# A change to a kernel

A Trainium2 kernel in raw Bass. Each change is traced through the code before it is run; then its result is given, and at the end why.

## The inputs

From the reference program:

~~~python
D_MODEL = 1024
BATCH = 1
SEQ = 256
DEPTH = 2
CHUNK = 64
Q_BLOCK = 128
RMS_EPS = 1e-6
LN_EPS = 1e-5
ROPE_THETA = 500000.0
ROPE_FRACTION = 4
DIFF_HEADS = D_MODEL // 256
DIFF_HEAD_DIM = 64
DIFF_WIDTH = DIFF_HEADS * 2 * DIFF_HEAD_DIM
CONV_CHANNELS = D_MODEL - DIFF_WIDTH
CONV_WIDTH = 31
SSM_CHANNELS = D_MODEL // 4
SSM_GROUP = 16
SSM_GROUPS = SSM_CHANNELS // SSM_GROUP
SSM_STATE = 64
DT_MIN = 1e-3
DT_MAX = 1e-1
MLA_V_DIM = 128
MLA_HEADS = (D_MODEL - SSM_CHANNELS) // MLA_V_DIM
MLA_NOPE_DIM = 128
MLA_ROPE_DIM = 64
MLA_Q_RANK = D_MODEL // 4
MLA_KV_RANK = D_MODEL // 8
MLA_ROPE_THETA = 10000.0
D_FF = -(-8 * D_MODEL // (3 * 256)) * 256
EVEN_IN = 3 * DIFF_WIDTH + 2 * CONV_CHANNELS
ODD_IN = SSM_CHANNELS + MLA_Q_RANK + MLA_KV_RANK + MLA_ROPE_DIM
GRID_W = 64
CTX_LEN = 256
HEAD_DIM = 64
NA_HEADS = 8
NA_WIN_H = 8
NA_WIN_W = 16
GQA_Q_HEADS = 8
GQA_KV_HEADS = 2
GQA_REP = GQA_Q_HEADS // GQA_KV_HEADS
NA_WIDTH = NA_HEADS * HEAD_DIM
EPS = 1e-6
def setup_inputs(seed=0):
    out = dict(first_inputs(seed))
    for name, value in second_inputs(seed + 1).items():
        if name != "x":
            out[name + "_2"] = value
    return out
def setup_inputs(seed=0):
    import zlib
    import numpy as np
    out = dict(_drawn_inputs(seed))
    spreads = {}
    factors = {'l0_mix_post': 2.814,
     'l0_subln': 3.302,
     'l0_conv_ln_g': 3.852,
     'l0_conv_ln_b': 3.678,
     'l0_ffn_pre': 3.1,
     'l0_ffn_post': 4.4,
     'l1_mix_pre': 4.204,
     'l1_mix_post': 5.059,
     'l1_a_re': 8.0,
     'l1_a_im': 2.829,
     'l1_log_dt': 3.027,
     'l1_b_re': 4.218,
     'l1_b_im': 3.778,
     'l1_c_re': 3.853,
     'l1_c_im': 4.103,
     'l1_b_glu': 8.0,
     'l1_q_norm': 8.0,
     'l1_kv_norm': 5.542,
     'l1_ffn_pre': 4.02,
     'l1_ffn_post': 6.093,
     'b_mod_2': 5.56,
     'norm1_2': 8.0,
     'na_rpb_2': 8.0,
     'q_gain_2': 8.0,
     'k_gain_2': 8.0,
     'norm2_2': 5.361,
     'final_norm_2': 2.82}
    for name, (base, spread) in spreads.items():
        noise = np.random.default_rng([zlib.crc32(name.encode()), seed]).standard_normal(out[name].shape)
        drawn = base * np.exp(spread * noise) if base else spread * noise
        out[name] = __import__('jax').numpy.asarray(drawn.astype(out[name].dtype))
    for name, factor in factors.items():
        out[name] = (out[name] * factor).astype(out[name].dtype)
    return out
~~~

## The kernel

This version passes the check below. Parts that the changes do not touch are left out, as marked.

~~~python
from contextlib import ExitStack
import numpy as np
import concourse.bass as bass
from concourse import mybir
F32 = mybir.dt.float32
F32R = mybir.dt.float32r
I32 = mybir.dt.int32
ALU = mybir.AluOpType
ACT = mybir.ActivationFunctionType
AX_X = mybir.AxisListType.X
P = 128
D = 1024
SEQ = 256
TT = SEQ // P
KD = D // P
FF = -(-8 * D // (3 * 256)) * 256
HALF = 1024
RING = 6
LINE = 24
GU_W = 256
FF_STEPS = FF // GU_W
GU_CH = KD * 2 * GU_W // HALF
# ... lines 23 to 34 left out
HD, NAH, GQH, GKV = 64, 8, 8, 2
RPB_R, RPB_C = 15, 31
CTX, XS = 0, 1
# ... lines 38 to 48 left out
    at, out = 0, {}
# ... lines 50 to 57 left out
    p, first = np.arange(P), np.array(WINDOWS)
# ... lines 59 to 69 left out
    strip, half = np.arange(P)[:, None] // 32, np.arange(48)[None, :] // 24
# ... lines 71 to 137 left out
class Plan:
    def __init__(self):
        self.count, self.tiles, self.order, self.first, self.source = 0, {}, [], {}, {}
# ... lines 141 to 143 left out
    def gemm(self, name, w, widths, at=None, pair=None, halves=1, modulated=(), k_groups=None):
# ... lines 145 to 149 left out
        self.first[name] = self.count
        tiles, col, rows = [], 0, w.shape[0] // P
        for n, width in enumerate(widths):
# ... lines 153 to 165 left out
        self.tiles[name] = tiles
# ... lines 167 to 170 left out
        self.first[name] = self.count
# ... lines 172 to 175 left out
        self.first[name] = self.count
# ... lines 177 to 179 left out
        tile, part = divmod(self.mod_taken[l], KD // 2)
# ... lines 181 to 185 left out
    def split(self, end):
        return end - sum(j < end for j in self.whole)
    def end(self, name):
        at = self.order.index(name) + 1
        return self.first[self.order[at]] if at < len(self.order) else self.count
def build(nc, a, out):
    plan = Plan()
# ... lines 193 to 207 left out
    for s, l in ((CTX, 0), (XS, 0), (CTX, 1), (XS, 1)):
# ... lines 209 to 216 left out
        plan.gemm(f"o_{n}", a["w_o_2"][l], [512] * 2)
        f_in = a["w_ffn_in_2"][l]
        plan.ffn(f"ffn_{n}", f_in[:, 0:FF], f_in[:, FF:2 * FF], a["w_ffn_out_2"][l])
# ... lines 220 to 227 stand in the diff
    norm_no = {n: i for i, n in enumerate(NORMS)}
    RES = ["out0", "ffn0", "out1", "ffn1", "o_c0", "ffn_c0", "o_x0", "ffn_x0", "o_x1", "ffn_x1"]
    res_no = {n: i for i, n in enumerate(RES)}
    GATED = RES[4:]
    gate_no = {n: i for i, n in enumerate(GATED)}
    AHEAD = {"mix_c0": "ffn1", "mix_x0": "ffn_c0", "mix_c1": "ffn_x0"}
    EARLY = [*AHEAD, "mix_x1"]
    UNDIVIDED = {"mix0": None, "ffn0": "out0", "mix1": "ffn0", "ffn1": "out1"}
# ... lines 236 to 241 stand in the diff
    late_end = {n: late_base[n] + LATE_MOD[n][2] for n in LATE_MOD}
    FIRST_LOWS = 6
    STEPS, PRELUDE, LEAD = NAH + GQH, 5, 2
# ... lines 245 to 254 left out
    with ExitStack() as stack:
        def sb(name, shape, dt=F32, st=stack):
            return st.enter_context(nc.sbuf_tensor(name, shape, dt))
        def sem(name):
            return stack.enter_context(nc.semaphore(name))
# ... lines 260 to 263 left out
        mod = sb("mod", [P, 2, 4, 12, 2])
        small = sb("small", [P, 400])
        rdiag = sb("rdiag", [P, TT, P])
# ... lines 267 to 270 left out
        wh = sb("wh", [P, RING, HALF], F32R)
        wl = sb("wl", [P, RING, HALF], F32R)
        X = sb("X", [P, TT, D])
        Y = sb("Y", [P, TT, D])
        xh = sb("xh", [P, KD, SEQ], F32R)
        xl = sb("xl", [P, KD, SEQ], F32R)
        xf = sb("xf", [P, 2, 512])
        gain = sb("gain", [P, D])
# ... lines 279 to 284 left out
        C = extra[:, :].rearrange("p (t d) -> p t d", t=TT)
# ... lines 286 to 370 left out
        bias = view("b2", 2, NAH, 4, 32)
# ... lines 372 to 379 left out
        early = gates[:, 0, :].rearrange("p (t d) -> p t d", t=TT)
# ... lines 381 to 394 left out
        bank = [stack.enter_context(nc.psum_tensor(f"bank{i}", [P, 512], F32)) for i in range(8)]
# ... lines 396 to 400 left out
        gub, gub0 = bank[4:6], bank[0:2]
# ... lines 402 to 411 left out
        ident = C_("ident")
# ... lines 413 to 420 left out
        def words(t):
            return t.bitcast(F32)
# ... lines 423 to 428 left out
        sumsq, std, rstd, sumsq4, spare = scalars(TT), scalars(TT), scalars(TT), scalars(4), scalars(1)
# ... lines 430 to 437 left out
        nscale, csilu = scalars(8), scalars(16)
        dt, mag4, th, th4, th64, kf, cs, fre, fim, t8a, t8b, den = (scalars(8) for _ in range(12))
        ki = scalars(8).bitcast(I32)
        fgain = arena[:, 0:D]
# ... lines 442 to 448 stand in the diff
        tap_set, tap_used, tap_out = sem("tap_set"), sem("tap_used"), sem("tap_out")
        raw_loaded = [sem(f"raw_loaded{i}") for i in range(RING)]
        hi_ready, lo_ready, chunk_used = sem("hi_ready"), sem("lo_ready"), sem("chunk_used")
        const_set = sem("const_set")
        norm_ss, norm_std, norm_xn = sem("norm_ss"), sem("norm_std"), sem("norm_xn")
        norm_tr, norm_col, norm_xt, xt_split = sem("norm_tr"), sem("norm_col"), sem("norm_xt"), sem("xt_split")
        evac, o_rows, res_half = sem("evac"), sem("o_rows"), sem("res_half")
        y_half, res_ss, res_std, res_done = (sem(n) for n in ("y_half", "res_ss", "res_std", "res_done"))
        silu_ready, h_ready, hid_tr, hid_split = sem("silu_ready"), sem("h_ready"), sem("hid_tr"), sem("hid_split")
        dve_step, act_step = sem("dve_step"), sem("act_step")
        c_silu, c_set, disc_a, disc_v, b_bar, b_tr, b_ev = (sem(n) for n in ("c_silu", "c_set", "disc_a", "disc_v", "b_bar", "b_tr", "b_ev"))
        lam_p, lam_e = sem("lam_p"), sem("lam_e")
        mod_row, mod_tr, mod_ready = sem("mod_row"), sem("mod_tr"), sem("mod_ready")
        mod_loaded, mod_acc, mod_added = [sem("mod_loaded0"), sem("mod_loaded1")], sem("mod_acc"), sem("mod_added")
# ... lines 463 to 477 left out
        gate_sig, m_ready, m_tr, m_ev, gate_mm, gate_set, fin_ss, fin_std, fin, fin_half, fin_root, fin_gain, fin_act, end_done = (
            sem(n) for n in ("gate_sig", "m_ready", "m_tr", "m_ev", "gate_mm", "gate_set", "fin_ss", "fin_std", "fin", "fin_half", "fin_root", "fin_gain", "fin_act", "end_done"))
        def pair_of(name, i):
            if name in ("in_c0", "in_x0", "in_x1") and i >= PRELUDE:
                return bank[4], bank[5]
            if name in ("uq", "ukv"):
                return bank[2 * ((i + (name == "ukv")) % 2)], bank[2 * ((i + (name == "ukv")) % 2) + 1]
            p = 2 * ((plan.first_pair[name] + i) % 3)
            return bank[p], bank[p + 1]
        def turn_banks(name):
# ... lines 488 to 495 left out
            job = name.replace("mix_", "in_").replace("mix", "in").replace("m_", "o_")
            return [b for b in bank[0:6] if b not in pair_of(job, 0)]
        mod_rows = rdiag.rearrange("p t c -> p (t c)")
        def window_rows(g, r):
            at = 64 * (r % 2) + WINDOWS[g]
# ... lines 501 to 509 stand in the diff
            def load_x(half, loaded):
                for t in range(TT):
                    sp.dma_start(X[:, t, half], a["x"][t * P:t * P + P, half]).then_inc(loaded, 16)
# ... lines 513 to 515 left out
            def slot_free(j):
                if j >= RING and j - RING in plan.whole:
                    sp.wait_ge(chunk_used, j - RING + 1)
                elif j >= RING:
                    sp.wait_ge(lo_ready, plan.split(j - RING + 1))
                    if j - RING < FIRST_LOWS:
                        sp.wait_ge(lo_first, j - RING + 1)
            def load(j):
                w, k, rows, col, width = plan.source[j]
                slot_free(j)
                dst = raw[:, j % RING, 0:rows * width].rearrange("p (k n) -> p k n", k=rows)
                src = w[k * P:(k + rows) * P, col:col + width].rearrange("(k p) n -> p k n", p=P)
                if rows > 1:
                    h = rows // 2
                    parts = [(dst[:, 0:h], src[:, 0:h]), (dst[:, h:], src[:, h:])]
                else:
                    h = width // 2
                    parts = [(dst[:, :, 0:h], src[:, :, 0:h]), (dst[:, :, h:], src[:, :, h:])]
                if j == 0:
                    sp.dma_start(*parts[0]).then_inc(first_row_in, 16)
                    h = width // 2
                    parts = [(dst[:, 1:, 0:h], src[:, 1:, 0:h]), (dst[:, 1:, h:], src[:, 1:, h:])]
                for d, s in parts:
                    sp.dma_start(d, s).then_inc(raw_loaded[j % RING], 16)
            def load_gu(slot, gate, up, c, col):
                dst = raw[:, slot, :].rearrange("p (k n) -> p k n", k=2)
# ... lines 542 to 688 left out
        def _(act):
            at = [0]
            def hi_until(end):
                for j in range(at[0], min(end, plan.count)):
                    if j in plan.whole:
                        continue
                    s = j % RING
                    n = size(j) if j in plan.source else HALF
                    first = 0
                    if j == 0:
                        first = n // 2
                        act.wait_ge(first_row_in, 16)
                        nc.scalar.activation(wh[:, s, 0:first], raw[:, s, 0:first], ACT.Copy).then_inc(first_row_hi, 1)
                    act.wait_ge(raw_loaded[s], 32 * (j // RING + 1))
                    if j >= RING:
                        act.wait_ge(chunk_used, j - RING + 1)
                    nc.scalar.activation(wh[:, s, first:n], raw[:, s, first:n], ACT.Copy).then_inc(hi_ready, 1)
                at[0] = max(at[0], end)
# ... lines 707 to 709 left out
            def step(ins):
                steps[0] += 1
                ins.then_inc(act_step, 1)
            def settle():
                act.wait_ge(act_step, steps[0])
# ... lines 715 to 718 left out
            def norm_roots(name, src, ready):
                n = norm_no[name]
                prepare_roots()
                for t in range(TT):
                    ready(t)
                    if TT * n + t:
                        act.wait_ge(norm_ss, TT * n + t)
                    nc.scalar.activation(xf.rearrange("p a b -> p (a b)"), src[:, t, :], ACT.Square,
                                         accum_out=sumsq[:, t:t + 1]).then_inc(norm_ss, 1)
# ... lines 728 to 735 stand in the diff
                    act.wait_ge(res_half, g + t + 1)
                    settle()
# ... lines 738 to 752 stand in the diff
                    act.wait_ge(norm_tr, 4 * early_no[name] + pair + 1)
                    for k in (2 * pair, 2 * pair + 1):
                        src = banks[pair][:, 256 * (k % 2):256 * (k % 2) + 256]
                        nc.scalar.activation(src, src, ACT.Identity, scale=scale(k), bias=shift(k)).then_inc(norm_xt, 1)
            def norm_high(name, gains, pairs):
                for pair in pairs:
                    if pair == 3:
                        act.wait_ge(xt_split, split_at[name] + 2)
                    for k in (2 * pair, 2 * pair + 1):
                        act.wait_ge(norm_col, KD * col_no[name] + k + 1)
                        nc.scalar.activation(xh[:, k, :], column(name, k), ACT.Identity, scale=V_(gains, k), bias=zero)\
                          .then_inc(norm_xt, 1)
# ... lines 765 to 814 left out
            def residual_done(name, t):
                act.wait_ge(res_done, TT * res_no[name] + t + 1)
# ... lines 817 to 1076 left out
            for c in range(SSM_T):
                nc.scalar.activation(yv[:, 256 * c:256 * c + 256], scratch[:, 256 * c:256 * c + 256], ACT.Sigmoid,
                                     bias=V_("b_glu", c)).then_inc(z_sig, 1)
            post_gemm("out1")
            undivided_norm("ffn1", "l1_ffn_pre", 3, plan.first["ffn1"])
            ffn("ffn1", sg1, ahead=lambda: norm_roots("mix_c0", C, lambda t: act.wait_ge(ctx_in, 16)))
# ... lines 1083 to 1096 stand in the diff
                    act.wait_ge(qt_tr, q + 1)
                    nc.scalar.activation(dst, src[:, :].rearrange("p (a b) -> p a b", a=2), ACT.Copy).then_inc(qt_ev, 1)
            def load_bias(l, part):
                table, n = bias.rearrange("p b h d u -> p (b h d u)"), slice(4 * P * part, 4 * P * part + 4 * P)
                act.dma_start(table[:, n], a["rpb"][l, :, n]).then_inc(bias_in, 16)
            def evac_in(name, s):
                n = ("c0", "x0", "c1", "x1").index(name)
                act.wait_ge(g_sq, n + 1)
                nc.scalar.activation(gsd, gsq, ACT.Sqrt, scale=1.0 / HD, bias=eps6).then_inc(g_std, 1)
            def half_block(s, l, ahead=lambda: None):
                name = f"{'cx'[s]}{l}"
                if name == "x1":
                    act.wait_ge(scale_set, norm_no["mix_x1"] - 3)
# ... lines 1110 to 1129 left out
                tiles = [tile[2][0][0] for tile in plan.tiles[f"in_{name}"]]
# ... lines 1131 to 1137 left out
                def exps(u):
# ... lines 1139 to 1144 left out
                    nc.scalar.activation(p_slots[u % 4][:, 0:keys], unit_bank(u)[:, 0:keys], ACT.Exp,
                                         bias=nmax[:, g % 4:g % 4 + 1], accum_out=rsum2[:, u % 8:u % 8 + 1])\
# ... lines 1147 to 1172 left out
                act.wait_ge(evac, plan.tile_no[f"in_{name}"] + 9)
# ... lines 1174 to 1176 left out
                for pair in range(4):
                    act.wait_ge(m_tr, 4 * n + pair + 1)
                    nc.scalar.activation(xh[:, 2 * pair:2 * pair + 2, :],
# ... lines 1180 to 1187 stand in the diff
                    if name != "x1" else [], ahead)
                tail(f"ffn_{name}")
            half_block(CTX, 0, lambda: norm_roots("mix_x0", X, lambda t: residual_done("ffn1", t)))
            half_block(XS, 0, lambda: norm_roots("mix_c1", C, lambda t: residual_done("ffn_c0", t)))
# ... lines 1192 to 1194 left out
            def last_square(t, n):
# ... lines 1196 to 1199 left out
                nc.scalar.activation(xf[:, n, :], X[:, t, 512 * n:512 * n + 512], ACT.Square, accum_out=sumsq4[:, m:m + 1]).then_inc(fin_ss, 1)
# ... lines 1201 to 1217 left out
        def _(dve):
            v = nc.vector
            steps = [0]
            def step(ins):
                steps[0] += 1
                ins.then_inc(dve_step, 1)
            def settle(back=0):
                dve.wait_ge(dve_step, steps[0] - back)
            def split(k, n, src, done):
                h = xh[:, k:k + n, :]
                shaped = src.rearrange("p (a b) -> p a b", a=n)
                step(v.tensor_copy(h, shaped))
                settle()
                v.tensor_tensor(xl[:, k:k + n, :], shaped, words(h), ALU.subtract).then_inc(done, 1)
            def norm_rows(name, src):
                n = norm_no[name]
                for t in range(TT):
                    dve.wait_ge(norm_std, TT * n + t + 1)
                    if name in EARLY:
                        step(v.reciprocal(rstd[:, t:t + 1], std[:, t:t + 1]))
                        settle()
# ... lines 1239 to 1271 stand in the diff
            def norm_backs(name):
                n = norm_no[name]
                for t in range(TT):
                    dve.wait_ge(norm_std, TT * n + t + 1)
                    v.reciprocal(back[:, t:t + 1], std[:, t:t + 1]).then_inc(norm_xn, 1)
                dve.wait_ge(norm_xn, TT * n + TT)
            def tile_done(name, i):
                dve.wait_ge(chunk_used, plan.tiles[name][i][2][-1][0] + 1)
            def take(name, i, put):
                tile_done(name, i)
                width = plan.tiles[name][i][1]
# ... lines 1283 to 1285 left out
            def post(name, banks, after_halves=lambda: None):
# ... lines 1287 to 1289 left out
                def product(n, t):
                    dve.wait_ge(res_ss, r + 2 * n + t + 1)
                    v.tensor_tensor(branch(n, t), banks[n][t][:, :], gain[:, 512 * n:512 * n + 512], ALU.mult)\
                     .then_inc(y_half, 1)
                def root(t):
                    dve.wait_ge(res_std, r // 2 + t + 1)
                    step(v.reciprocal(rstd[:, t:t + 1], std[:, t:t + 1]))
                    settle()
# ... lines 1298 to 1540 left out
                def scaled(out, x, factor):
                    step(v.scalar_tensor_tensor(out=out, in0=x, scalar=scale[:, t:t + 1], in1=factor, op0=ALU.mult, op1=ALU.mult))
# ... lines 1543 to 1818 left out
            def norm_scale(s, l, which):
                g = V_(f"norm{1 if which == 1 else 2}_{l}")
                v.scalar_tensor_tensor(out=as24(nscale), in0=mod_cols(l, which, s), scalar=1.0, in1=as24(g),
                                       op0=ALU.add, op1=ALU.mult).then_inc(scale_set, 1)
            def gate_spread(name, dst):
# ... lines 1824 to 1843 stand in the diff
                for t in range(TT):
                    for n in range(2):
# ... lines 1846 to 1849 left out
                    v.tensor_tensor(dst[:, t, 512:], accb[1][t][:, :], dst[:, t, 512:], ALU.add).then_inc(res_done, 1)
            def head_norm(name, s, l, first):
                n = ("c0", "x0", "c1", "x1").index(name)
                heads = GQH + GKV - first
                flat = p2.rearrange("p a b -> p (a b)")
                rows = gst_c1 if name == "c1" else gst
# ... lines 1856 to 1869 left out
                for t in range(TT):
                    x = xs_[t]
                    scaled = 4 * n + 2 * t + 1
# ... lines 1873 to 1912 left out
            def half_block(s, l, last_addition=lambda: None, ahead=None):
# ... lines 1914 to 2024 left out
                def m_split(pair):
# ... lines 2026 to 2028 left out
                    v.tensor_tensor(xl[:, k, :], src, words(xh)[:, k, :], ALU.subtract).then_inc(xt_split, 1)
# ... lines 2030 to 2037 left out
                gate_spread(f"o_{name}", gain)
                norm_scale(s, l, 4)
                m_split(2)
                m_split(3)
# ... lines 2042 to 2048 stand in the diff
                else:
                    ffn(f"ffn_{name}", sg2, h2, ahead=ahead)
                return lambda: gated_ffn(f"ffn_{name}", dst)
            ffn("ffn1", sg1, h1, mod_blocks("ffn1"), ahead=lambda: early_norm(CTX, 0))
            rest_of_mod("ffn1")
            add = half_block(CTX, 0, lambda: post("ffn1", accb), lambda: early_norm(XS, 0))
            add = half_block(XS, 0, add, lambda: early_norm(CTX, 1))
            half_block(CTX, 1, add)
            half_block(XS, 1)
            def last_gated(t, n):
                half = slice(512 * n, 512 * n + 512)
                if (t, n) == (1, 1):
                    dve.wait_ge(chunk_used, plan.end("ffn_x1"))
# ... lines 2062 to 2067 left out
            def last_root(t):
                dve.wait_ge(fin_std, t + 1)
                v.reciprocal(rstd[:, t:t + 1], std[:, t:t + 1]).then_inc(fin_root, 1)
                dve.wait_ge(fin_root, t + 1)
            def last_rows(t, n):
                half = slice(512 * n, 512 * n + 512)
                v.scalar_tensor_tensor(out=Y[:, t, half], in0=X[:, t, half], scalar=rstd[:, t:t + 1], in1=fgain[:, half], op0=ALU.mult,
                                       op1=ALU.mult).then_inc(fin, 1)
# ... lines 2076 to 2090 left out
        def _(pe):
            mm, tr = nc.tensor.matmul, nc.tensor.transpose
            def chunk_ready(j):
                pe.wait_ge(hi_ready, plan.split(j + 1))
                pe.wait_ge(lo_ready, plan.split(j + 1))
            def product(dst, x_hi, x_lo, w_hi, w_lo, first, last):
                mm(dst, x_hi, w_hi, start=first, stop=False, skip_group_check=True)
                mm(dst, x_lo, w_hi, start=False, stop=False, skip_group_check=True)
                return mm(dst, x_hi, w_lo, start=False, stop=last, skip_group_check=True)
# ... lines 2100 to 2122 left out
            def tile_chunk(name, i, part, shift=0, rows_done=None):
                width, parts = plan.tiles[name][i][1:]
                j, k0, rows = parts[part]
                if j < FIRST_LOWS:
                    first_chunk(name, i, part)
                    return
                chunk_ready(j)
                s = j % RING
                by_row = [(r, t) for t in range(TT) for r in range(rows)]
                by_weight = [(r, t) for r in range(rows) for t in range(TT)]
                for r, t in by_row if rows_done else by_weight:
                    k = k0 + r
                    first, last = part == 0 and r == 0, part == len(parts) - 1 and r == rows - 1
                    w, x = slice(r * width, (r + 1) * width), slice(t * P, t * P + P)
                    ins = product(pair_of(name, i)[t][:, 0:width], xh[:, shift + k, x], xl[:, shift + k, x],
                                  wh[:, s, w], wl[:, s, w], first, last)
# ... lines 2139 to 2144 stand in the diff
                for part, (j, k0, rows) in enumerate(parts):
                    chunk_ready(j)
                    s = j % RING
                    for r in range(rows):
                        k = k0 + r
# ... lines 2150 to 2176 left out
            def keep_pace(n, b):
                for _ in range(n):
                    mm(b[:, 0:P], ones[:, :], ones[:, :], start=True, stop=True, skip_group_check=True)
            def mod_chunk(j):
# ... lines 2181 to 2184 left out
                for r in range(rows):
                    for half in range(2):
                        k, strip = k0 + r, 32 * (2 * r + half)
                        ins = mm(modbank[strip:strip + 32, 0:SEQ], cw[:, k, c],
                                 raw[:, j % RING, r * width + SEQ * half:r * width + SEQ * half + SEQ],
                                 start=n == 0 and k < 2, stop=n == PE_MOD_TILES[j >= plan.mod_end[0]] - 1 and k >= KD - 2,
                                 skip_group_check=True)
# ... lines 2192 to 2212 left out
            def turn(b, src, done):
                for i in range(2):
                    for t in range(TT):
                        ins = tr(b[:, 256 * i + P * t:256 * i + P * t + P], src(i, t), ident)
# ... lines 2217 to 2229 stand in the diff
                    if 0 in pairs:
                        pe.wait_ge(x_half, x_half_at[res] + TT)
                    else:
                        pe.wait_ge(res_done, TT * res_no[res] + TT)
                else:
                    pe.wait_ge(norm_xn, TT * n + TT)
                if name not in EARLY:
                    for k in range(2 * pairs[0], 2 * pairs[0] + 4):
                        for t in range(TT):
                            ins = tr(column(name, k)[:, P * t:P * t + P], rows[:, t, k * P:k * P + P], ident)
                        ins.then_inc(norm_col, 1)
                    return
                for pair in pairs:
                    if pair == 3 and AHEAD.get(name) in LATE_MOD:
                        pe.wait_ge(mod_ready, 4 * MOD_TURN[AHEAD[name]] + 4)
# ... lines 2245 to 2252 stand in the diff
                    if step > 1:
                        pe.wait_ge(h_ready, (0 if i is None else i * TT) + TT * (f * FF_STEPS + step))
                    for c in chunks:
                        pe.wait_ge(hi_ready, more + plan.split(j + c + 1))
# ... lines 2257 to 2263 stand in the diff
                                w = slice(k * 512, k * 512 + 512)
                                for t in range(TT):
                                    x = slice(t * P, t * P + P)
                                    mm(banks[t][:, :], xh[:, k, x], wh[:, s, w], start=k == 0, stop=False, skip_group_check=True)
                                    mm(banks[t][:, :], xh[:, k, x], wl[:, s, w], start=False, stop=False, skip_group_check=True)
                            x_ready(x_name, 1)
                            for k in range(2):
                                w = slice(k * 512, k * 512 + 512)
                                for t in range(TT):
                                    ins = mm(banks[t][:, :], xl[:, k, t * P:t * P + P], wh[:, s, w], start=False, stop=False,
                                             skip_group_check=True)
                            ins.then_inc(chunk_used, 1)
# ... lines 2276 to 2291 left out
                def down(j, i=None, step=0, first=False, last=False):
# ... lines 2293 to 2314 left out
                    for c in range(1 if last else 0, DN_CH):
                        pe.wait_ge(hi_ready, more + plan.split(j + c + 1))
                        pe.wait_ge(lo_ready, more + plan.split(j + c + 1))
# ... lines 2318 to 2320 left out
                        for n, t in ((0, 0), (1, 0), (0, 1), (1, 1)) if by_row else ((0, 0), (0, 1), (1, 0), (1, 1)):
                            w, x = slice(n * 512, n * 512 + 512), slice(t * P, t * P + P)
                            ins = product(accb[n][t][:, :], hh[:, c, x], hl[:, c, x], wh[:, s, w], wl[:, s, w],
                                          first and c == 0, ending)
                            if by_row and (n, t) != (1, 1):
                                ins.then_inc(end_done, 1)
# ... lines 2327 to 2337 stand in the diff
                between()
                gate_up(j1, step=1, chunks=range(1, ahead_of_turn))
                hidden_turn()
                gate_up(j1, step=1, chunks=range(ahead_of_turn, GU_CH))
# ... lines 2342 to 2655 left out
            tile_chunk("out1", 0, 3)
            tile_chunk("out1", 1, 3, rows_done=out_rows)
            ahead_of_norm("mod1_norm", "ffn1")
# ... lines 2659 to 2668 stand in the diff
                    pe.wait_ge(gate_set, 2 * n)
                for k in range(KD):
                    ins = column_rows((scratch, modbank)[k // 4][:, P * (k % 4):P * (k % 4) + P],
                                      mod[:, l, k % 4, 2 * which + k // 4, s:s + 1])
                ins.then_inc(gate_mm, 1)
            def half_block(s, l, context_turn=None):
# ... lines 2675 to 2677 left out
                def qk_turn(b):
                    what, half = (("gk", 0), ("gq", 0), ("gq", 1))[b]
                    pe.wait_ge(qkv_ready, ("c0", "x0", "c1", "x1").index(name) + 1)
# ... lines 2681 to 2829 left out
                pe.wait_ge(evac, plan.tile_no[f"o_{name}"] - 2)
                for part in range(4):
                    x_ready(f"m_{name}", part + 1)
                    tile_chunk(f"o_{name}", 0, part)
                    if part == 0:
# ... lines 2835 to 2847 stand in the diff
            half_block(XS, 1, half_block(CTX, 1))
def kernel(**inputs):
# ... lines 2850 to 2859 left out
~~~

## The check

Each version is built for the chip and then run in the instruction-level simulator with its race detector on. The run must end, and the outputs must be finite and agree with the reference within bounds. A version can fail by a data race, a semaphore race, a deadlock, NaN or inf, wrong values, a read of memory that it has not written, or a refusal by the build. The simulator fills memory that was never written with NaN and refuses most reads of bytes that still belong to an earlier tile. The race detector takes semaphore waits and drains, with what follows from them, as order. Queue order serves between TensorE's matmuls and transposes, except in the row-tile case below; on another engine it does not order a compute instruction's write after an earlier compute instruction's read, whatever the distance. It also counts as data races, when nothing orders them, two engines on one PSUM bank and 32-partition quadrant, reads included; two matmuls from different row tiles of one tiling mode into one bank and quadrant; and two Pool instructions in which different Q7 cores both read or both write the same 16 partitions, the cores being counted from each operand's start partition. A wait on an engine's compute instruction covers its earlier compute instructions. Most reads of SBUF or PSUM bytes last written under another tensor's name are refused, padding included.

## Change 1, to the kernel above

~~~diff
--- before.py
+++ after.py
@@ -220,8 +220,8 @@
     FFNS = [n for n in plan.order if n.startswith("ffn")]
     split_at, n_split = {}, 0
     for n, pairs in (("mix0", 4), ("out0", 4), ("ffn0", 4), ("mix1", 4), ("lat1", 2), ("out1", 1), ("ffn1", 4),
-                     ("mix_c0", 4), ("y_c0", 4), ("m_c0", 4), ("ffn_c0", 4), ("mix_x0", 4), ("y_x0", 4), ("m_x0", 4),
-                     ("ffn_x0", 4), ("mix_c1", 4), ("mix_x1", 4), ("y_x1", 4), ("m_x1", 4), ("ffn_x1", 4)):
+                     ("mix_c0", 4), ("y_c0", 4), ("m_c0", 4), ("ffn_c0", 8), ("mix_x0", 4), ("y_x0", 4), ("m_x0", 4),
+                     ("ffn_x0", 8), ("mix_c1", 4), ("mix_x1", 4), ("y_x1", 4), ("m_x1", 4), ("ffn_x1", 8)):
         split_at[n] = n_split
         n_split += pairs
     NORMS = ["mix0", "ffn0", "mix1", "ffn1", "mix_c0", "ffn_c0", "mix_x0", "ffn_x0", "mix_c1", "mix_x1", "ffn_x1"]
@@ -236,6 +236,10 @@
     SPREAD = ["ffn_c0", "ffn_x0", "ffn_x1"]
     col_no = {n: i for i, n in enumerate([*UNDIVIDED, *SPREAD])}
     early_no = {n: i for i, n in enumerate(EARLY)}
+    xt_at, n_xt = {}, 0
+    for n in NORMS:
+        xt_at[n] = n_xt
+        n_xt += KD * (TT if n in SPREAD else 1)
     x_half_at = {n: TT * i for i, n in enumerate(RES[0:4])}
     late_no = {n: i for i, n in enumerate(LATE_MOD)}
     late_base = {n: sum(blocks for _, _, blocks in list(LATE_MOD.values())[:i]) for i, n in enumerate(LATE_MOD)}
@@ -442,7 +446,7 @@
         con_in, vec_in, row_in, b_in, glu_in = (sem(n) for n in ("con_in", "vec_in", "row_in", "b_in", "glu_in"))
         x_in, ctx_in, gain_in, fgain_in, bias_in = (sem(n) for n in ("x_in", "ctx_in", "gain_in", "fgain_in", "bias_in"))
         v_in = sem("v_in")
-        root_spread, norm_mid = sem("root_spread"), sem("norm_mid")
+        root_spread, norm_mid, half_col = sem("root_spread"), sem("norm_mid"), sem("half_col")
         out_stored, x_in1, ident_in, lo_first = sem("out_stored"), sem("x_in1"), sem("ident_in"), sem("lo_first")
         first_row_in, first_row_hi = sem("first_row_in"), sem("first_row_hi")
         x_half, out_rows, acc_done = sem("x_half"), sem("out_rows"), sem("acc_done")
@@ -501,9 +505,12 @@
             return vv[XS][at:at + 32, r // 2, :]
         def last_of(name, n):
             return plan.tiles[name][n][2][-1][0] + 1
-        spread_bank = bank[2:4]
         def column(name, k):
             return turn_banks(name)[k % 4][:, 256 * (k // 4):256 * (k // 4) + 256]
+        def column_half(name, k, t):
+            if t and k >= 4:
+                return bank[3][:, P * (k - 4):P * (k - 4) + P]
+            return column(name, k)[:, P * t:P * t + P]
         block = stack.enter_context(nc.Block())
         @block.sync
         def _(sp):
@@ -728,8 +735,8 @@
                     act.wait_ge(norm_ss, TT * n + t + 1)
                     nc.scalar.activation(std[:, t:t + 1], sumsq[:, t:t + 1], ACT.Sqrt, scale=1.0 / D, bias=eps6)\
                       .then_inc(norm_std, 1)
-            def gated_roots(name, src):
-                n, g = norm_no[name], TT * (gate_no[name] // 2)
+            def gated_halves(name, src):
+                g = TT * (gate_no[name] // 2)
                 flat = xf.rearrange("p a b -> p (a b)")
                 prepare_roots()
                 for t in range(TT):
@@ -738,15 +745,16 @@
                     step(nc.scalar.activation(flat[:, 0:512], src[:, t, 0:512], ACT.Square, accum_out=sumsq4[:, t:t + 1]))
                 settle()
                 step(nc.scalar.activation(sumsq4[:, 2:4], sumsq4[:, 0:2], ACT.Identity, scale=1.0 / D, bias=eps6))
-                hi_until(plan.first[name] + GU_CH + 1)
-                settle()
-                for t in range(TT):
-                    residual_done("o" + name[3:], t)
-                    act.wait_ge(norm_ss, TT * n + t)
-                    nc.scalar.activation(flat[:, 512:], src[:, t, 512:], ACT.Square, accum_out=sumsq[:, t:t + 1]).then_inc(norm_ss, 1)
-                    act.wait_ge(norm_ss, TT * n + t + 1)
-                    nc.scalar.activation(std[:, t:t + 1], sumsq[:, t:t + 1], ACT.Sqrt, scale=1.0 / D, bias=sumsq4[:, 2 + t:3 + t])\
-                      .then_inc(norm_std, 1)
+            def gated_root(name, src, t):
+                n = norm_no[name]
+                flat = xf.rearrange("p a b -> p (a b)")
+                settle()
+                residual_done("o" + name[3:], t)
+                act.wait_ge(norm_ss, TT * n + t)
+                nc.scalar.activation(flat[:, 512:], src[:, t, 512:], ACT.Square, accum_out=sumsq[:, t:t + 1]).then_inc(norm_ss, 1)
+                act.wait_ge(norm_ss, TT * n + t + 1)
+                nc.scalar.activation(std[:, t:t + 1], sumsq[:, t:t + 1], ACT.Sqrt, scale=1.0 / D, bias=sumsq4[:, 2 + t:3 + t])\
+                  .then_inc(norm_std, 1)
             def norm_turned(name, scale, shift):
                 n, banks = norm_no[name], turn_banks(name)
                 for pair in range(KD // 2):
@@ -1083,14 +1091,26 @@
             hi_until(plan.end("ffn1") + RING - 2)
             def mod_col(l, which, k, s):
                 return mod[:, l, k % 4, 2 * which + k // 4, s:s + 1]
-            def mod_norm(name, s, l, shift, meanwhile):
-                gated_roots(name, (C, X)[s])
-                meanwhile()
-                g = SPREAD.index(name)
-                for k in range(KD):
-                    act.wait_ge(norm_mid, KD * g + k + 1)
-                    nc.scalar.activation(xh[:, k, :], column(name, k), ACT.Identity, bias=mod_col(l, shift, k, s))\
-                      .then_inc(norm_xt, 1)
+            def mod_norm(name, s, l, shift):
+                src, g, first = (C, X)[s], SPREAD.index(name), plan.first[name]
+                def shifted_high(t, pairs):
+                    rows = slice(t * P, t * P + P)
+                    for k in range(2 * pairs[0], 2 * pairs[-1] + 2):
+                        act.wait_ge(norm_mid, KD * (TT * g + t) + k + 1)
+                        nc.scalar.activation(xh[:, k, rows], column_half(name, k, t), ACT.Identity, bias=mod_col(l, shift, k, s))\
+                          .then_inc(norm_xt, 1)
+                hi_until(first + 2)
+                gated_halves(name, src)
+                gated_root(name, src, 0)
+                hi_until(first + 3)
+                shifted_high(0, (0, 1))
+                hi_until(first + 4)
+                shifted_high(0, (2,))
+                gated_root(name, src, 1)
+                shifted_high(0, (3,))
+                hi_until(first + RING)
+                for pair in range(4):
+                    shifted_high(1, (pair,))
             def evac_qk(name, s, first, last):
                 for b, (dst, src) in list(enumerate(qk_banks(name, s)))[first:last]:
                     q = qt_at[name] + b
@@ -1180,8 +1200,7 @@
                                          turn_banks(f"m_{name}")[pair][:, :].rearrange("p (a b) -> p a b", a=2),
                                          ACT.Copy).then_inc(m_ev, 1)
                 tail(f"o_{name}")
-                mod_norm(f"ffn_{name}", s, l, 3,
-                         lambda: hi_until(plan.end(f"o_{name}") + RING))
+                mod_norm(f"ffn_{name}", s, l, 3)
                 if name != "x1":
                     act.wait_ge(xt_split, split_at[f"m_{name}"] + 4)
                 ffn(f"ffn_{name}", sg2, [lambda part=part: load_bias(("c0", "x0").index(name), part) for part in range(4)]
@@ -1239,33 +1258,56 @@
                         v.tensor_scalar(early[:, t, :], src[:, t, :], rstd[:, t:t + 1], None, ALU.mult).then_inc(norm_xn, 1)
                     else:
                         v.reciprocal(rstd[:, t:t + 1], std[:, t:t + 1]).then_inc(norm_xn, 1)
-            def spread_norm(name, shift):
+            def spread_norm(name, shift, last_rows):
                 n, g = norm_no[name], SPREAD.index(name)
-                norm_rows(name, None)
+                def root(t):
+                    dve.wait_ge(norm_std, TT * n + t + 1)
+                    v.reciprocal(rstd[:, t:t + 1], std[:, t:t + 1]).then_inc(norm_xn, 1)
+                def spread_root(t):
+                    dve.wait_ge(root_spread, TT * g + t + 1)
+                    step(v.tensor_copy(rdiag[:, t, :], bank[2][:, 0:P]))
+                    settle()
+                def scaled(t, pair):
+                    rows = slice(t * P, t * P + P)
+                    for k in (2 * pair, 2 * pair + 1):
+                        dve.wait_ge(half_col, 3 * g + (1, 2 + t)[k >= 4])
+                        v.scalar_tensor_tensor(out=column_half(name, k, t), in0=column_half(name, k, t), scalar=nscale[:, k:k + 1],
+                                               in1=rdiag[:, t, :], op0=ALU.mult, op1=ALU.mult).then_inc(norm_mid, 1)
+                def low(t, pair):
+                    rows = slice(t * P, t * P + P)
+                    for k in (2 * pair, 2 * pair + 1):
+                        dve.wait_ge(norm_xt, xt_at[name] + KD * t + k + 1)
+                        ins = v.scalar_tensor_tensor(out=xl[:, k, rows], in0=column_half(name, k, t), scalar=shift(k),
+                                                     in1=words(xh)[:, k, rows], op0=ALU.add, op1=ALU.subtract)
+                        ins.then_inc(xt_split, 1) if k % 2 else step(ins)
                 dve.wait_ge(scale_set, n - 3)
-                for t in range(TT):
-                    dve.wait_ge(root_spread, TT * g + t + 1)
-                    step(v.tensor_copy(rdiag[:, t, :], spread_bank[t][:, 0:P]))
-                settle()
+                root(0)
+                spread_root(0)
+                scaled(0, 0)
+                scaled(0, 1)
+                low(0, 0)
+                scaled(0, 2)
+                low(0, 1)
+                last_rows()
+                scaled(0, 3)
+                low(0, 2)
+                low(0, 3)
+                root(1)
+                spread_root(1)
+                scaled(1, 0)
                 for pair in range(4):
-                    for k in (2 * pair, 2 * pair + 1):
-                        dve.wait_ge(norm_col, KD * col_no[name] + k + 1)
-                        v.scalar_tensor_tensor(out=column(name, k), in0=column(name, k), scalar=nscale[:, k:k + 1],
-                                               in1=rdiag.rearrange("p t c -> p (t c)"), op0=ALU.mult, op1=ALU.mult).then_inc(norm_mid, 1)
-                    for k in (2 * pair, 2 * pair + 1):
-                        dve.wait_ge(norm_xt, KD * n + k + 1)
-                        ins = v.scalar_tensor_tensor(out=xl[:, k, :], in0=column(name, k), scalar=shift(k), in1=words(xh)[:, k, :],
-                                                     op0=ALU.add, op1=ALU.subtract)
-                        ins.then_inc(xt_split, 1) if k % 2 else step(ins)
+                    if pair < 3:
+                        scaled(1, pair + 1)
+                    low(1, pair)
             def norm_splits(name):
                 n = norm_no[name]
                 for pair in range(KD // 2):
-                    dve.wait_ge(norm_xt, KD * n + 2 * pair + 2)
+                    dve.wait_ge(norm_xt, xt_at[name] + 2 * pair + 2)
                     split(2 * pair, 2, turn_banks(name)[pair][:, :], xt_split)
             def norm_low(name, gains, pairs):
                 for pair in pairs:
                     for k in (2 * pair, 2 * pair + 1):
-                        dve.wait_ge(norm_xt, KD * norm_no[name] + k + 1)
+                        dve.wait_ge(norm_xt, xt_at[name] + k + 1)
                         ins = v.scalar_tensor_tensor(out=xl[:, k, :], in0=column(name, k), scalar=V_(gains, k), in1=words(xh)[:, k, :],
                                                      op0=ALU.mult, op1=ALU.subtract)
                         ins.then_inc(xt_split, 1) if k % 2 else step(ins)
@@ -1824,20 +1866,23 @@
                 dve.wait_ge(gate_mm, gate_no[name] + 1)
                 for i, b in enumerate((scratch, modbank)):
                     v.tensor_copy(dst[:, 512 * i:512 * i + 512], b[:, :]).then_inc(gate_set, 1)
+            def gated_rows(name, dst, n, t):
+                half = slice(512 * n, 512 * n + 512)
+                b = pair_of(name, n)[t]
+                if (n, t) == (1, 0):
+                    dve.wait_ge(o_rows, gate_no[name] // 2 + 1)
+                else:
+                    tile_done(name, n)
+                step(v.tensor_tensor(b[:, :], b[:, :], gain[:, half], ALU.mult))
+                settle()
+                ins = v.tensor_tensor(dst[:, t, half], b[:, :], dst[:, t, half], ALU.add)
+                ins.then_inc(res_done if n == 1 else res_half, 1)
+                if t == TT - 1:
+                    v.engine_nop().then_inc(evac, 1)
             def gated_gemm(name, dst):
                 dve.wait_ge(gate_set, 2 * gate_no[name] + 2)
-                for n in range(2):
-                    half = slice(512 * n, 512 * n + 512)
-                    for t, b in enumerate(pair_of(name, n)):
-                        if (n, t) == (1, 0):
-                            dve.wait_ge(o_rows, gate_no[name] // 2 + 1)
-                        else:
-                            tile_done(name, n)
-                        step(v.tensor_tensor(b[:, :], b[:, :], gain[:, half], ALU.mult))
-                        settle()
-                        ins = v.tensor_tensor(dst[:, t, half], b[:, :], dst[:, t, half], ALU.add)
-                        ins.then_inc(res_done if n == 1 else res_half, 1)
-                    v.engine_nop().then_inc(evac, 1)
+                for n, t in ((0, 0), (0, 1), (1, 0)):
+                    gated_rows(name, dst, n, t)
             def gated_ffn(name, dst):
                 dve.wait_ge(gate_set, 2 * gate_no[name] + 2)
                 dve.wait_ge(chunk_used, plan.end(name))
@@ -2042,7 +2087,8 @@
                 dst = (C, X)[s]
                 gate_spread(f"ffn_{name}", gain2)
                 gated_gemm(f"o_{name}", dst)
-                spread_norm(f"ffn_{name}", lambda k: mod[:, l, k % 4, 6 + k // 4, s:s + 1])
+                spread_norm(f"ffn_{name}", lambda k: mod[:, l, k % 4, 6 + k // 4, s:s + 1],
+                            lambda: gated_rows(f"o_{name}", dst, 1, 1))
                 if f"ffn_{name}" in LATE_MOD:
                     ffn(f"ffn_{name}", sg2, h2, mod_blocks(f"ffn_{name}"), ahead=ahead)
                     rest_of_mod(f"ffn_{name}")
@@ -2139,6 +2185,21 @@
                     if rows_done and (r, t) == (rows - 1, 0):
                         ins.then_inc(rows_done, 1)
                 ins.then_inc(chunk_used, 1)
+            def tile_rows(name, i, t, after):
+                width, parts = plan.tiles[name][i][1:]
+                x = slice(t * P, t * P + P)
+                for part, (j, k0, rows) in enumerate(parts):
+                    chunk_ready(j)
+                    s = j % RING
+                    for r in range(rows):
+                        w, k = slice(r * width, (r + 1) * width), k0 + r
+                        ins = product(pair_of(name, i)[t][:, 0:width], xh[:, k, x], xl[:, k, x], wh[:, s, w], wl[:, s, w],
+                                      part == 0 and r == 0, part == len(parts) - 1 and r == rows - 1)
+                    if t == TT - 1:
+                        ins.then_inc(chunk_used, 1)
+                    elif part == len(parts) - 1:
+                        ins.then_inc(o_rows, 1)
+                    after(part)
             def turned_tile(name, i, grouped):
                 pe.wait_ge(evac, plan.tile_no[name] + i - 2)
                 parts = plan.tiles[name][i][2]
@@ -2217,13 +2278,8 @@
                 ins.then_inc(done, 1)
             def rows_turn(name, pairs=range(4)):
                 n = norm_no[name]
-                rows = early if name in EARLY else C if name == "ffn_c0" else X
-                if name in SPREAD:
-                    if 0 in pairs:
-                        pe.wait_ge(res_half, TT * (gate_no[f"o{name[3:]}"] // 2 + 1))
-                    else:
-                        pe.wait_ge(res_done, TT * res_no[f"o{name[3:]}"] + TT)
-                elif name == "mix0":
+                rows = early if name in EARLY else X
+                if name == "mix0":
                     pe.wait_ge((x_in1, x_in)[0 in pairs], 16 * TT)
                 elif name in UNDIVIDED:
                     res = UNDIVIDED[name]
@@ -2245,8 +2301,46 @@
                     if name == "mix_x1" and pair == 2:
                         pe.wait_ge(evac, plan.tile_no["in_c1"] + 2)
                     turn(turn_banks(name)[pair], lambda i, t: rows[:, t, (2 * pair + i) * P:(2 * pair + i + 1) * P], norm_tr)
+            def half_turn(name, half, ts):
+                rows = C if name == "ffn_c0" else X
+                for t in ts:
+                    if half:
+                        pe.wait_ge(res_done, TT * res_no[f"o{name[3:]}"] + t + 1)
+                    else:
+                        pe.wait_ge(res_half, TT * (gate_no[f"o{name[3:]}"] // 2) + t + 1)
+                    for k in range(4 * half, 4 * half + 4):
+                        ins = tr(column_half(name, k, t), rows[:, t, k * P:k * P + P], ident)
+                ins.then_inc(half_col, 1)
+            def root_row(name, t):
+                pe.wait_ge(norm_xn, TT * norm_no[name] + t + 1)
+                tr(bank[2][:, 0:P], rstd[:, t:t + 1].broadcast_to([P, P]), ident).then_inc(root_spread, 1)
             def ffn(name, h, between=lambda: None, ahead=None):
                 f, j0 = FFNS.index(name), plan.first[name]
+                def gate_up_rows(t, after):
+                    x = slice(t * P, t * P + P)
+                    at = split_at[name] + 4 * t
+                    for c in range(GU_CH):
+                        pe.wait_ge(hi_ready, plan.split(j0 + c + 1))
+                        pe.wait_ge(lo_ready, plan.split(j0 + c + 1))
+                        s = (j0 + c) % RING
+                        if c == 0:
+                            pe.wait_ge(norm_xt, xt_at[name] + KD * t + 2)
+                            for k in range(2):
+                                w = slice(k * 512, k * 512 + 512)
+                                mm(gub0[t][:, :], xh[:, k, x], wh[:, s, w], start=k == 0, stop=False, skip_group_check=True)
+                                mm(gub0[t][:, :], xh[:, k, x], wl[:, s, w], start=False, stop=False, skip_group_check=True)
+                            pe.wait_ge(xt_split, at + 1)
+                            for k in range(2):
+                                ins = mm(gub0[t][:, :], xl[:, k, x], wh[:, s, k * 512:k * 512 + 512], start=False, stop=False,
+                                         skip_group_check=True)
+                        else:
+                            pe.wait_ge(xt_split, at + c + 1)
+                            for r in range(2):
+                                k, w = 2 * c + r, slice(r * 512, r * 512 + 512)
+                                ins = product(gub0[t][:, :], xh[:, k, x], xl[:, k, x], wh[:, s, w], wl[:, s, w], False, k == KD - 1)
+                        if t == TT - 1:
+                            ins.then_inc(chunk_used, 1)
+                        after(c)
                 def gate_up(j, i=None, step=0, x_name=None, chunks=range(GU_CH)):
                     more = 0 if i is None else i * RING
                     banks = gub if step else gub0
@@ -2257,7 +2351,7 @@
                         pe.wait_ge(lo_ready, more + plan.split(j + c + 1))
                         s = (j + c) % RING
                         if x_name and c == 0:
-                            pe.wait_ge(norm_xt, KD * norm_no[x_name] + 2)
+                            pe.wait_ge(norm_xt, xt_at[x_name] + 2)
                             if x_name in UNDIVIDED:
                                 pe.wait_ge(y_half, 4 * res_no[UNDIVIDED[x_name]] + 4)
                             for k in range(2):
@@ -2327,11 +2421,19 @@
                             elif ending and (n, t) != (1, 1):
                                 ins.then_inc(acc_done, 1)
                         ins.then_inc(chunk_used, 1)
-                gate_up(j0, x_name=name, chunks=range(1))
                 if name in UNDIVIDED:
+                    gate_up(j0, x_name=name, chunks=range(1))
                     x_ready(name, 2)
                     rows_turn(name, (2, 3))
-                gate_up(j0, x_name=name, chunks=range(1, GU_CH))
+                    gate_up(j0, x_name=name, chunks=range(1, GU_CH))
+                else:
+                    def last_root(c):
+                        if c == 2:
+                            half_turn(name, 1, (1,))
+                        if c == 3:
+                            root_row(name, 1)
+                    gate_up_rows(0, last_root)
+                    gate_up_rows(1, lambda c: None)
                 j1 = j0 + GU_CH
                 ahead_of_turn = GU_CH - 1 if name in UNDIVIDED else GU_CH // 2
                 gate_up(j1, step=1, chunks=range(1))
@@ -2659,10 +2761,6 @@
             ffn("ffn1", h1, lambda: mod_turn(2), "mix_c0")
             def column_rows(dst, column):
                 return tr(dst, column.broadcast_to([P, P]), ident)
-            def root_rows(name):
-                for t in range(TT):
-                    pe.wait_ge(norm_xn, TT * norm_no[name] + t + 1)
-                    column_rows(spread_bank[t][:, 0:P], rstd[:, t:t + 1]).then_inc(root_spread, 1)
             def gate_rows(name, s, l, which):
                 n = gate_no[name]
                 if n % 2:
@@ -2835,13 +2933,16 @@
                         m_turns(1)
                 gate_rows(f"ffn_{name}", s, l, 5)
                 pe.wait_ge(evac, plan.tile_no[f"o_{name}"] - 1)
-                for part in range(4):
-                    tile_chunk(f"o_{name}", 1, part, rows_done=o_rows if part == 3 else None)
-                rows_turn(f"ffn_{name}", (0, 1))
-                pe.wait_ge(gate_set, 2 * gate_no[f"ffn_{name}"] + 2)
-                rows_turn(f"ffn_{name}", (2, 3))
-                root_rows(f"ffn_{name}")
-                keep_pace(8, gub0[0])
+                tile_rows(f"o_{name}", 1, 0, lambda part: None)
+                def first_root(part):
+                    if part == 0:
+                        pe.wait_ge(gate_set, 2 * gate_no[f"ffn_{name}"] + 2)
+                        half_turn(f"ffn_{name}", 0, (0, 1))
+                    if part == 1:
+                        half_turn(f"ffn_{name}", 1, (0,))
+                    if part == 2:
+                        root_row(f"ffn_{name}", 0)
+                tile_rows(f"o_{name}", 1, 1, first_root)
                 ffn(f"ffn_{name}", h2, ahead={"c0": "mix_x0", "x0": "mix_c1"}.get(name))
             half_block(CTX, 0)
             half_block(XS, 0)
~~~

### Trace

**Step 1. Hunks in diff order.**
- `split_at`: eight `xt_split` increments for each of ffn_c0, ffn_x0 and ffn_x1.
- `xt_at`: cumulative base of `norm_xt`, 16 per SPREAD norm and 8 otherwise.
- `half_col`: new semaphore.
- `spread_bank` goes. `column_half(name, k, t)` arrives: t=1 with k>=4 lies in `bank[3]`, 128 columns each, the rest in the halves of `column`.
- ACT: `gated_roots` becomes `gated_halves` and `gated_root(t)`. `mod_norm` writes `xh` per row tile with `hi_until` calls between.
- DVE: `spread_norm` works per row tile on `rdiag`, `nscale`, `xl`, `norm_mid`, `xt_split`. `norm_splits` and `norm_low` use `xt_at`. `gated_rows` is cut out, with (1,1) postponed through `last_rows`.
- PE: `tile_rows`, `half_turn`, `root_row` (`bank[2]`) and `gate_up_rows` (`gub0`) are added. `rows_turn` loses SPREAD. `root_rows` and `keep_pace(8, gub0[0])` go.

**Step 2. Counts of `norm_xt` and `xt_split`.** NORMS starts mix0, ffn0, mix1, ffn1, mix_c0, so `xt_at["ffn_c0"]` is 40 and `xt_at["mix_x0"]` is 56. ACT gives 8 for t=0 and 8 for t=1. The DVE waits `xt_at + 8*t + k + 1`: 41 first, 56 last. `low` increments `xt_split` on odd k, four times per t, giving eight. PE waits `at + c + 1` with `at = split_at + 4*t`. These agree.

**Step 3. `half_col` and `norm_mid`.** Each norm gives three `half_col` increments: half 0 for both t, half 1 for t=0, half 1 for t=1. The DVE waits 3g+1 for k<4, 3g+2 for t=0 with k>=4, and 3g+3 for t=1 with k>=4. The match is exact. `norm_mid` takes 16 per norm and ACT waits `8*(2g+t)+k+1`, from 1 to 16 for g=0.

**Step 4. Can the new interleaving deadlock?** `tile_rows(o,1,0)` ends with `o_rows`, and the DVE evacuates (1,0), giving `res_done` for t=0. In the second pass, part 0 increments `chunk_used` before `after(0)` waits on `gate_set` and `res_half`, both from earlier DVE work. Part 1 then needs `res_done` for t=0. Part 2 needs `norm_xn` from `root(0)`, which needs ACT's `gated_root(0)`. ACT precedes that with `tail(f"o_{name}")`, whose last chunk needs `chunk_used` first-2, part 1 of the second pass, released before `after(1)`. Its later call, `hi_until(first+3)`, issues nothing more.

DVE `low(0,1)` needs ACT's k=2,3, independent of the postponed rows. `last_rows` needs the final part of o tile 1, and PE gets there after `root_row(0)`. ACT's `gated_root(1)` needs `last_rows`, which precedes `low(0,3)` on the DVE. In `gate_up_rows(0)`, c=2 needs `res_done` for t=1, and c=3 needs all four splits and then `norm_xn` for t=1; nothing in DVE or ACT before those waits needs the later PE work. No cycle shows. The lows' issue places are partly left out.

**Step 5. Are `xh` and `xl` overwritten while o tile 1 still reads them?** ACT writes rows 0:128 for t=0 while PE's second pass reads `x = slice(128, 256)`. The first pass finished before `o_rows`, which the DVE waited on before `res_done`. Rows 128:256 are written after `res_done` for t=1, which follows `tile_done`. Disjoint or ordered.

**Step 6. `bank[2]` and `rdiag`.** `root_row(0)` fills `bank[2]`; the DVE copies it to `rdiag[:,0,:]` and settles. `root_row(1)` waits for `norm_xn` of t=1, issued later on the DVE after that settle, so the rewrite is ordered. The definition of `turn_banks` for SPREAD names is left out, so only `bank[2]` and `bank[3]` are named exactly.

**Step 7. The t=0 banks on DVE and ACT.** `column` uses `turn_banks(name)[k % 4]`, so k and k+1 lie in different list entries and k shares with k+4. The DVE does `scaled(0,0)`, `scaled(0,1)`, `low(0,0)`, `scaled(0,2)`. Before k=4 writes the bank of k=0, `low(0,0)` has waited for `norm_xt` of k=0,1. Before k=6, `low(0,1)` waited for k=2,3. While ACT reads k=0, the DVE may write k=1 or k=2, in other banks. The rotation keeps the engines apart.

**Step 8. Does that rotation survive for t=1, k>=4?** The new line is:

`return bank[3][:, P * (k - 4):P * (k - 4) + P]`

For k=4,5,6,7 the columns are 0:128, 128:256, 256:384 and 384:512 of a single bank, all 128 partitions. The DVE's `scaled(1,2)` runs

`v.scalar_tensor_tensor(out=column_half(name, k, t), in0=column_half(name, k, t), ...).then_inc(norm_mid, 1)`

for k=4 and then k=5. For g=0, k=4 raises `norm_mid` to 13. ACT in `shifted_high(1, (2,))` waits `8*1+4+1 = 13` and issues `activation(xh[:, 4, rows], column_half(name, 4, 1), ...)`, a read of `bank[3]`. The DVE goes to k=5 waiting only on `half_col` 3, already satisfied, and reads and writes `bank[3]` columns 128:256. Nothing orders ACT's k=4 read against the DVE's k=5 instruction.

**Step 9. Could some other wait order the pair?** ACT waits on `norm_mid` 13, not 14, before k=4, so the read does not follow k=5. The DVE has no wait on `norm_xt` for k=4 until `low(1,2)`. In the loop over pairs, pair 1 issues `scaled(1,2)` then `low(1,1)`, which waits for k=2,3 only; pair 2 issues `scaled(1,3)`, writing k=6,7 in `bank[3]`, before `low(1,2)` waits on k=4,5. So the k=6,7 writes are also unordered with ACT's reads of k=4,5. Then `low(1,2)` reads `bank[3]` while ACT reads k=6. ACT's `hi_until(first + RING)` lies before the whole t=1 loop and adds no ordering here. The Trainium skill's page "PSUM — Partial Sum Buffer" says that accesses by two engines to one bank and quadrant collide even at disjoint columns, reads included, and the check counts this as a data race.

**Step 10. Remaining places.** `half_turn(name, 1, (1,))` writes `bank[3]` only after `res_done` for t=1, past the DVE's last use if that bank held o tile 1. Transposes of fp32 and the [P,1] broadcast keep the operand forms used before, in PSUM and SBUF. `mod_col` and `shift(k)` both address 2*3=6 plus k//4. No new tensor is read before being written.

**Step 11. Weighing.** Counts, deadlock order and values hold as far as the printed lines go. The finding of steps 8 and 9 needs no hidden line: `bank[3]` is named outright and both engines' waits are printed. It occurs in the first SPREAD norm, ffn_c0. The forecast is a PSUM bank conflict between VectorE and ScalarE, reported as a data race.

Verdict before the run: it fails with a data race (chance of passing: 4 in 100).

### Result

The version failed with a data race.

~~~text
PsumBankConflict: PSUM bank conflict (core 0): Activation READ(bank3) and the earlier DVE WRITE(bank3) both use PSUM bank 3, partitions 0-31, and nothing orders them: the earlier instruction is DVE instruction #1003 and engine Activation is only synchronized with DVE instructions through #998.
Prior Instruction I-6945 : DVE TensorScalarPtr wait:S[half_col]>=3 out=[dt.float32@bank3_set+384:[[512, 128], [1, 128]]] in=[dt.float32@bank3_set+384:[[512, 128], [1, 128]], dt.float32@small_set+202:[[400, 128], [1, 1]], dt.float32@rdiag_set+128:[[256, 128], [1, 128]]] op0=AluOpType.mult reverse0=False op1=AluOpType.mult reverse1=False apply_transpose=False is_tensor_scalar_addr=False is_scalar_tensor_tensor=True is_tensor_tensor_scan=False negate_second_output=False  update:S[norm_mid]++1
Current Instruction I-3667 : ACT Activation wait:S[norm_mid]>=13 out=[dt.float32r@xh_set+1152:[[2048, 128], [1, 128]]] in=[dt.float32@bank3_set:[[512, 128], [1, 128]], dt.float32@mod_set+14:[[192, 128], [1, 1]], 1, 0] func=ActivationFunctionType.Identity  update:S[norm_xt]++1
~~~

## Trying a fix

Steps 8 and 9 found this fault. ACT I-3667 reads k=4 at `bank3_set` after `norm_mid` 13, the DVE through #998, while DVE #1003 writes k=7 at `bank3_set+384`. A repair must finish all four scalings before ACT's first read and all four reads before `low(1,2)`.

~~~diff
--- before.py
+++ after.py
@@ -1097,5 +1097,5 @@
                     rows = slice(t * P, t * P + P)
                     for k in range(2 * pairs[0], 2 * pairs[-1] + 2):
-                        act.wait_ge(norm_mid, KD * (TT * g + t) + k + 1)
+                        act.wait_ge(norm_mid, KD * (TT * g + t) + (KD if t and k >= 4 else k + 1))
                         nc.scalar.activation(xh[:, k, rows], column_half(name, k, t), ACT.Identity, bias=mod_col(l, shift, k, s))\
                           .then_inc(norm_xt, 1)
@@ -1277,5 +1277,5 @@
                     rows = slice(t * P, t * P + P)
                     for k in (2 * pair, 2 * pair + 1):
-                        dve.wait_ge(norm_xt, xt_at[name] + KD * t + k + 1)
+                        dve.wait_ge(norm_xt, xt_at[name] + KD * t + (KD if t and k >= 4 else k + 1))
                         ins = v.scalar_tensor_tensor(out=xl[:, k, rows], in0=column_half(name, k, t), scalar=shift(k),
                                                      in1=words(xh)[:, k, rows], op0=ALU.add, op1=ALU.subtract)
~~~

ACT now reads `bank[3]` only after `norm_mid` 16 for ffn_c0, and the DVE reads it back only after `norm_xt` 56. Neither wait closes a cycle: `scaled(1,3)` precedes `low(1,2)`, and `low(1,1)` needs only k=2,3. No count or allocation changes. The remaining risk is a second fault behind the first, in the left-out `turn_banks` or the order of the weight splits; passing is more likely than not. Chance of passing: 79 in 100.

The patched version passed the check.

The run confirms that no race is reported once both engines wait for all four blocks of `bank[3]`, and that the added waits close no cycle; the patched version was not run on a chip. The patch cures the fault and gives up the overlap of scaling, shift and low parts in that bank. "A repair must finish all four scalings" is too strict: with the same issue order, ACT could read k=4,5 between `scaled(1,2)` and `scaled(1,3)` if waits put those reads after the first and before the second, and k=6,7 after the second and before `low(1,2)`. Spreading the blocks over two banks with a matching order would also do. Neither wait was tested alone.

## Why change 1 failed

The rule is in the check and in the Trainium skill's page "PSUM — Partial Sum Buffer": two engines on one bank and quadrant must be ordered, even at disjoint columns.

Before the change, `column` spread neighbouring k over different banks, and each pair's low parts waited on `norm_xt` before the next pair was scaled. `bank[3]` held only a root row, which ACT did not read in this norm.

By the PSUM page such an overlap on a chip raises `PSUM_COLLISION`, and colliding reads mostly return wrong data, while a write that collides only with a read landed intact. ACT only reads bank 3 here, so wrong reads are the danger on a chip (not run).

The trace in hindsight. The forecast was right. Steps 8 and 9 decided it and hold: the first set the wait of one engine against the unguarded accesses of the other, and the second looked for any other wait that could order them. Steps 4, 6, 7 and 10 leaned in part on left-out lines: where the lows are issued, what `turn_banks` returns and which banks o tile 1 holds. The failing run does not settle those doubts. The patched version, which keeps the same semaphore counts and the t=0 order, ran to the end without a deadlock or a reported conflict.

To carry over. When a pipeline between two engines moves its blocks to new PSUM places, map every block to its bank and quadrants and, for each access of one engine, read or write, find what orders it before or after each access of the other engine there; disjoint columns do not help.
